# A change to a kernel

A Trainium2 kernel in raw Bass. Each change is traced through the code before it is run; then its result is given, and at the end why.

## The inputs

From the reference program:

~~~python
D_MODEL = 1024
BATCH = 1
SEQ = 1024
DEPTH = 1
N_META = 16
SSM_WIDTH = 1024
SSM_GROUP = 16
SSM_GROUPS = SSM_WIDTH // SSM_GROUP
SSM_STATE = 64
DT_MIN = 1e-3
DT_MAX = 1e-1
HGRN_WIDTH = 1024
HGRN_HEAD_DIM = 128
HGRN_HEADS = HGRN_WIDTH // HGRN_HEAD_DIM
HGRN_CHUNK = 16
D_FF = 2816
CONV_WIDTH = 3
EPS = 1e-6
IN_COLS = SSM_WIDTH + 4 * HGRN_WIDTH + 2 * D_MODEL
DEPTH_2 = 2
GRID_W = 64
CTX_LEN = 256
POOL_WINDOWS = (2, 4, 8, 16)
POOL_GROUPS = len(POOL_WINDOWS)
POOL_GROUP_DIM = D_MODEL // 8
POOL_WIDTH = POOL_GROUPS * POOL_GROUP_DIM
SGU_HEADS = 4
SGU_HEAD_DIM = D_MODEL // 8
SGU_WIDTH = SGU_HEADS * SGU_HEAD_DIM
CHUNK = 128
AB_IN = 2 * POOL_WIDTH + 3 * SGU_WIDTH
AB_MIX = POOL_WIDTH + SGU_WIDTH
FNET_HEADS = 4
FNET_HEAD_DIM = D_MODEL // 8
FNET_WIDTH = FNET_HEADS * FNET_HEAD_DIM
MLA_HEADS = 8
QK_NOPE = 64
QK_ROPE = 32
V_DIM = 64
Q_LORA = D_MODEL // 4
KV_LORA = D_MODEL // 8
MLA_WIDTH = MLA_HEADS * V_DIM
CD_MIX = FNET_WIDTH + MLA_WIDTH
Q_BLOCK = 128
def setup_inputs(seed=0):
    out = dict(first_inputs(seed))
    for name, value in second_inputs(seed + 1).items():
        if name != "x":
            out[name + "_2"] = value
    return out
def setup_inputs(seed=0):
    import zlib
    import numpy as np
    out = dict(_drawn_inputs(seed))
    spreads = {}
    factors = {'mix_norm_g': 3.55,
     'ssm_lambda_re': 64.0,
     'ssm_lambda_im': 3.138,
     'ssm_log_dt': 3.21,
     'ssm_b_re': 4.493,
     'ssm_b_im': 4.443,
     'ssm_c_re': 4.468,
     'ssm_c_im': 4.458,
     'hgrn_norm_g': 8.0,
     'ffn_norm_g': 4.077,
     'conv_b': 7.816,
     'final_norm_g': 2.891,
     'ctx_2': 8.0,
     'c_ctx_2': 8.0,
     'ab_b_mod_2': 8.0,
     'ab_pool_scale_2': 8.0,
     'ab_sgu_b_2': 8.0,
     'ab_ln_b_2': 5.548,
     'cd_b_mod_2': 8.0,
     'cd_q_norm_2': 8.0,
     'cd_kv_norm_2': 8.0,
     'cd_w_q_up_2': 8.0,
     'cd_w_kv_up_2': 4.381,
     'cd_ln_b_2': 5.703,
     'cd_fnet_w_2': 2.93}
    for name, (base, spread) in spreads.items():
        noise = np.random.default_rng([zlib.crc32(name.encode()), seed]).standard_normal(out[name].shape)
        drawn = base * np.exp(spread * noise) if base else spread * noise
        out[name] = __import__('jax').numpy.asarray(drawn.astype(out[name].dtype))
    for name, factor in factors.items():
        out[name] = (out[name] * factor).astype(out[name].dtype)
    return out
~~~

## The kernel

This version passes the check below. Parts that the changes do not touch are left out, as marked.

~~~python
from contextlib import ExitStack, contextmanager
import numpy as np
import concourse.bass as bass
from concourse import mybir
F32 = mybir.dt.float32
F32R = mybir.dt.float32r
ACT = mybir.ActivationFunctionType
ALU = mybir.AluOpType
AX = mybir.AxisListType
P = 128
D = 1024
DT = D // P
SEQ, META = 1024, 16
# ... lines 14 to 25 left out
CTX = 256
T2 = SEQ + CTX
ALPHA = 4.0 ** 0.25
POOLS = (2, 4, 8, 16)
NH, NOPE, ROPE, VD = 8, 64, 32, 64
# ... lines 31 to 53 left out
    def sb(self, name, shape, dt=F32):
        return self.ctx.enter_context(self.nc.sbuf_tensor(f"{self.name}_{name}", list(shape), dt))
# ... lines 56 to 66 left out
class Chain:
    def __init__(self, eng, sem, n=0):
        self.eng, self.sem, self.n = eng, sem, n
    def inc(self, ins):
        ins.then_inc(self.sem, 1)
        self.n = self.n + 1
        return self.n
    def do(self, ins):
        self.eng.wait_ge(self.sem, self.inc(ins))
# ... lines 76 to 83 left out
    mm = None
    for b, c0, w in pieces(n):
# ... lines 86 to 92 left out
def dense(nc, name, weights, mt, kt, x, n, epi, sides=(), side_at=None, store=None, extra=None, steps=(0, 0),
# ... lines 94 to 96 left out
    with Phase(nc, name) as ph:
# ... lines 98 to 116 left out
        e.ph, e.side, e.out, e.ps, e.n, e.cols = ph, side, [o[:, 0:n] for o in out], ps, n, slice(first, first + n)
# ... lines 118 to 122 left out
        with nc.Block() as block:
# ... lines 124 to 168 left out
            def _(act):
                ch = Chain(act, act_step)
                def high(m, j, i):
                    if not (warm and isinstance(i, int) and i == 0):
                        act.wait_ge(w_landed[j], 16 * (i + 1) - early)
                    act.activation(wh[j][:, :], stage[j], ACT.Copy).then_inc(high_ready, 1)
# ... lines 175 to 241 left out
def inverse_root(act, out, mean_square, eps, scale, sem, n=0):
    act.activation(out, mean_square, ACT.Ln, bias=eps, scale=scale).then_inc(sem, 1)
    act.wait_ge(sem, n + 1)
    act.activation(out, out, ACT.Exp, scale=-0.5).then_inc(sem, 1)
def prepare_input(nc, c, x_in, x, acc):
    with Phase(nc, "pre") as ph:
# ... lines 248 to 251 left out
        squared, used, step = ph.sem("squared"), ph.sem("used"), ph.sem("step")
        with nc.Block() as block:
# ... lines 254 to 267 left out
            def _(dve):
                ch = Chain(dve, step)
                for m in range(DT):
# ... lines 271 to 276 left out
                    else:
                        ins = dve.tensor_tensor(acc[:, :], acc[:, :], s[m % 2][:, :], ALU.add)
                    ins.then_inc(used, 1)
                    dve.wait_ge(used, m + 1)
def epi_scale_store(scale):
    def epi(e):
        def act(eng, m, j, i, ch):
            pass
        def dve(eng, m, j, i, ch):
# ... lines 286 to 288 left out
            else:
                ins = eng.tensor_tensor(o, pview(e.ps[j], e.n), sview(scale[:, e.cols], e.n), ALU.mult)
# ... lines 291 to 361 left out
def hgrn(nc, c, t, pin, x, mod):
# ... lines 363 to 372 left out
    with Phase(nc, "hgrn") as ph:
# ... lines 374 to 385 left out
        S = ph.sb("S", (P, NC, P))
# ... lines 387 to 396 left out
        af, ab = ph.sem("scalar_front"), ph.sem("scalar_back")
# ... lines 398 to 407 left out
        with nc.Block() as block:
            @block.sync
            def _(sp):
# ... lines 411 to 426 left out
                def o_next(h):
                    sp.wait_ge(ab, AB.at(h, "silu"))
# ... lines 429 to 453 left out
            def _(act):
# ... lines 455 to 460 left out
                def exponentials(h, j):
                    act.wait_ge(vf, VF.at(h, "g_b"))
                    act.activation(e1[:, :], fp[:, :], ACT.Exp).then_inc(af, 1)
                    act.activation(e2[:, :], fp[:, :], ACT.Exp, scale=-1.0).then_inc(af, 1)
                    act.activation(gg[j][:, 0:CP], gx[:, 0:CP], ACT.Exp).then_inc(af, 1)
                def v_rows(h):
                    act.wait_ge(pf, PF.at(h, "v_turned"))
                    act.activation(vt[:, 0:8, :].rearrange("p b x -> p (b x)"), flat[:, 0:1024], ACT.Copy)
                    act.activation(vt[0:CH, 8, :], flat[0:CH, 1024:1152], ACT.Copy).then_inc(af, 1)
                def k_rows(h):
# ... lines 471 to 475 left out
                    ins.then_inc(ab, 1)
                def step(h, j, last):
# ... lines 478 to 484 left out
                    act.activation(so[:, :], og[:, :], ACT.Silu).then_inc(ab, 1)
                    act.activation(warm[:, :], c["eps"][:, :], ACT.Exp)
                    act.wait_ge(pb, PB.at(h, "out"))
                    act.activation(square[:, :], po[:, 0:T1], ACT.Square).then_inc(ab, 1)
                    act.activation(raw[:, :], po[:, 0:T1], ACT.Copy).then_inc(ab, 1)
# ... lines 490 to 504 left out
            def _(pe):
# ... lines 506 to 527 left out
                def step(h, j, last):
# ... lines 529 to 534 left out
                    pe.wait_ge(ab, AB.at(h, "k_rows"))
# ... lines 536 to 559 left out
                    pe.wait_ge(ab, AB.at(h, "raw"))
# ... lines 561 to 565 left out
                    if not last:
                        pe.wait_ge(ab, AB.at(h, "log_square"))
# ... lines 568 to 573 left out
            def _(dve):
# ... lines 575 to 599 left out
                def step(h, j, last):
# ... lines 601 to 626 left out
                    dve.wait_ge(ab, AB.at(h, "root"))
# ... lines 628 to 646 left out
def split_y(nc, yc, yt, x):
    with Phase(nc, "split_y") as ph:
# ... lines 649 to 652 left out
        moved, moved_high, step = ph.sem("moved"), ph.sem("moved_high"), ph.sem("step")
        with nc.Block() as block:
# ... lines 655 to 668 left out
            def _(act):
                for m in range(DT):
                    act.wait_ge(landed[m % 2], 16 * (m // 2 + 1))
                    if m >= 2:
                        act.wait_ge(stored[m % 2], 16 * (m // 2))
                        act.wait_ge(step, m - 1)
                    act.activation(b[m % 2][:, :].rearrange("p (c t) -> p c t", t=TAU),
                                   a[m % 2][:, :].rearrange("p (t c) -> p c t", t=TAU), ACT.Copy).then_inc(moved, 1)
                    act.wait_ge(moved, m + 1)
                    act.activation(x[0][:, m, :], b[m % 2][:, :], ACT.Copy).then_inc(moved_high, 1)
            @block.vector
            def _(dve):
                for m in range(DT):
                    dve.wait_ge(moved_high, m + 1)
                    dve.tensor_tensor(x[1][:, m, :], b[m % 2][:, :], x[0][:, m, :].bitcast(F32),
                                      ALU.subtract).then_inc(step, 1)
def s5(nc, c, t, pin, up, yc):
    NP, NQ = NPAIR, 8
    with Phase(nc, "s5") as outer:
# ... lines 688 to 694 left out
        with Phase(nc, "s5w") as ph:
# ... lines 696 to 699 left out
            th, kk, r, ab, co, si, mag = (small(n) for n in ("th", "kk", "r", "ab", "co", "si", "mag"))
# ... lines 701 to 712 left out
            landed, step, sc = ph.sem("landed"), ph.sem("vector_step"), ph.sem("scalar_step")
# ... lines 714 to 721 left out
            with nc.Block() as block:
# ... lines 723 to 741 left out
                def _(act):
                    act.wait_ge(landed, 16 * len(loads))
                    act.activation(dt[:, :], dt[:, :], ACT.Exp).then_inc(sc, 1)
                    act.wait_ge(step, 2)
                    act.activation(mag[:, :], x1[:, :], ACT.Exp).then_inc(sc, 1)
                    act.wait_ge(step, 11)
                    act.activation(si[:, :], r[:, :], ACT.Sin).then_inc(sc, 1)
                    act.activation(co[:, :], ab[:, :], ACT.Sin).then_inc(sc, 1)
                    for m in range(DT):
# ... lines 751 to 753 left out
                        act.activation(after[m % 2].rearrange("p (t c) -> p c t", t=TAU),
                                       before[m % 2].rearrange("p (c t) -> p c t", t=TAU), ACT.Copy).then_inc(moved, 1)
                    act.wait_ge(b_ready, 1)
                    for b, v in zip(bb, (b_re, b_im)):
                        act.activation(b[0:SS, :, SG:2 * SG], v[0:SS, :, :], ACT.Copy).then_inc(spread, 1)
                        act.activation(b[SS:P, :, 3 * SG:4 * SG], v[SS:P, :, :], ACT.Copy).then_inc(spread, 1)
                    act.wait_ge(w_ready, 1)
                    for n in range(16):
                        act.wait_ge(turned, n + 1)
                        part, q = divmod(n, 8)
                        act.activation(win[:, part, 4 * q:4 * q + 4, :].rearrange("p a b -> p (a b)"),
                                       pst[:, n % 4, :], ACT.Copy).then_inc(turned_out, 1)
# ... lines 766 to 774 left out
                def _(dve):
# ... lines 776 to 786 left out
                    src = th
                    for part in (6.28125, 0.0019350051879882812, 3.019915981956752e-07):
                        ch.do(dve.scalar_tensor_tensor(out=r[:, :], in0=kk[:, :], scalar=-part, in1=src[:, :],
                                                       op0=ALU.mult, op1=ALU.add))
                        src = r
# ... lines 792 to 899 left out
        with Phase(nc, "s5m") as ph:
# ... lines 901 to 907 left out
            step, zeroed = ph.sem("vector_step"), ph.sem("zeroed")
# ... lines 909 to 914 left out
            with nc.Block() as block:
                @block.sync
                def _(sp):
                    for n in range(rounds):
                        for par in range(2):
                            sp.wait_ge(gelu, NT * (2 * n + par + 1))
                            for k in range(TAU):
                                dst = rows[k][:, 2 * NQ * n + par:2 * NQ * (n + 1):2, :]
                                sp.dma_start(dst, yv[SG * k:SG * k + SG, par, :, :]).then_inc(stored[par], 16)
# ... lines 924 to 980 left out
                def _(dve):
                    ch = Chain(dve, step)
                    tt = dve.tensor_tensor
                    def turns(n):
# ... lines 985 to 1006 left out
                    def turned_back(n):
                        for trip, (a, b) in enumerate(trips):
# ... lines 1009 to 1020 left out
                            dve.wait_ge(step, ch.n)
# ... lines 1022 to 1086 left out
def epi_gated_residual(mod, n):
    def epi(e):
        scaled = [e.ph.sb(f"scaled{j}", (P, n)) for j in range(2)]
        scaled_ready = e.ph.sem("scaled_ready")
        def act(eng, m, j, i, ch):
            eng.wait_ge(e.side_landed[0][j], 16 * (i + 1))
            eng.activation(scaled[j][:, :], e.side[0][j][:, :], ACT.Copy, scale=ALPHA).then_inc(scaled_ready, 1)
        def dve(eng, m, j, i, ch):
            eng.wait_ge(scaled_ready, m + 1)
            for s, (a, b) in enumerate(((0, SEQ), (SEQ, n))[:1 if n == SEQ else 2]):
                ins = eng.scalar_tensor_tensor(out=e.out[j][:, a:b], in0=e.ps[j][:, a:b],
# ... lines 1098 to 1104 left out
def modulate(act, sem, done, mod, m, x, v, h, n):
    for s, (a, b) in enumerate(((0, SEQ), (SEQ, n))):
        act.activation(h[:, a:b], v[:, a:b], ACT.Identity, bias=mod[:, m, s:s + 1],
                       scale=mod[:, DT + m, s:s + 1]).then_inc(sem, 1)
    act.wait_ge(sem, done + 2)
    act.activation(x[0][:, m, :], h[:, :], ACT.Copy).then_inc(sem, 1)
# ... lines 1111 to 1160 left out
def layer_norm(nc, name, c, vd, n, g, b, out, mod=None, x=None):
    with Phase(nc, name) as ph:
# ... lines 1163 to 1171 left out
        step, done, stored = ph.sem("step"), ph.sem("done"), ph.sem("stored")
        with nc.Block() as block:
# ... lines 1174 to 1182 left out
            def _(pe):
# ... lines 1184 to 1189 left out
                for m in range(DT):
                    pe.wait_ge(squared, m + 1)
                    for bk, c0, w in pieces(n):
                        mm = pe.matmul(pq[:, 512 * bk:512 * bk + w], c["ones"][:, :], sq[m % 2][:, c0:c0 + w],
# ... lines 1194 to 1196 left out
            def _(act):
                act.wait_ge(summed, 1)
                act.activation(mean[:, :], ps[:, 0:n], ACT.Copy, scale=1.0 / D).then_inc(summed, 1)
# ... lines 1200 to 1206 left out
                for m in range(DT if x is not None else 0):
# ... lines 1208 to 1212 left out
            def _(dve):
                ch = Chain(dve, step)
# ... lines 1215 to 1220 left out
                for m in range(DT + 1):
# ... lines 1222 to 1225 left out
                    if m and x is not None:
# ... lines 1227 to 1230 left out
def pool_and_gate(nc, c, t, z, x):
    NCK = T2 // P
    PAD, W = 8, 8 + SEQ + 16 + CTX + 8
    with Phase(nc, "mixer") as ph:
        a, ga, inv = ph.sb("a", (P, T2)), ph.sb("ga", (P, T2)), ph.sb("inv", (P, T2))
        pad = ph.sb("pad", (P, W))
        s = [ph.sb(f"s{k}", (P, W)) for k in range(4)]
        d, sga = ph.sb("d", (P, T2)), ph.sb("silu_a", (P, T2))
        pw, scale = ph.sb("pool_w", (P, 4, P)), ph.sb("pool_scale", (P, 4))
        u, v, gb = ph.sb("u", (P, T2)), ph.sb("v", (P, T2)), ph.sb("gb", (P, T2))
# ... lines 1241 to 1243 left out
        f, sgb = ph.sb("f", (P, NCK, P)), ph.sb("silu_b", (P, T2))
# ... lines 1245 to 1250 left out
        step, zeroed, rooted = ph.sem("step"), ph.sem("zeroed"), ph.sem("rooted")
# ... lines 1252 to 1254 left out
        seqs = ((PAD, 0, SEQ), (PAD + SEQ + 16, SEQ, CTX))
        with nc.Block() as block:
            @block.sync
            def _(sp):
                for dst, n in ((pw, "pool_w"), (scale, "pool_scale"), (sw, "sgu_w"), (sb_, "sgu_b")):
                    sp.dma_start(dst[:], t[n]).then_inc(small, 16)
# ... lines 1261 to 1278 left out
            def _(act):
                for g in range(4):
                    act.wait_ge(stats, g + 1)
                    act.activation(root[:, :], mv[:, :, 1], ACT.Sqrt, bias=c["eps"][:, 0:1]).then_inc(rooted, 1)
# ... lines 1283 to 1291 left out
            def _(pe):
                def turn(g):
# ... lines 1294 to 1296 left out
                    for b in range(NCK):
                        mm = pe.transpose(pt[:, P * b:P * b + P], v[:, P * b:P * b + P], c["ident"][:, :])
# ... lines 1299 to 1301 left out
                for g in range(4):
                    pe.wait_ge(diffed, g + 1)
                    for bk, c0, w in pieces(T2):
                        mm = pe.matmul(ps[:, c0:c0 + w], pw[:, g, :], d[:, c0:c0 + w], start=True, stop=True)
# ... lines 1306 to 1313 left out
            def _(dve):
                ch = Chain(dve, step)
# ... lines 1316 to 1320 left out
                for g in range(4):
                    dve.wait_ge(turned, g + 1)
                    for b in range(NCK):
                        ch.inc(dve.bn_stats(st[:, b, :], pt[:, P * b:P * b + P]))
                    dve.wait_ge(step, ch.n)
                    for b in range(NCK):
                        ch.inc(dve.bn_aggr(mv[:, b, :], st[:, b, :]))
                    dve.wait_ge(step, ch.n)
                    dve.sem_inc(stats, 1)
                    dve.wait_ge(a_in, 32 * (g + 1))
                    for p0, c0, n in seqs:
                        ch.inc(dve.tensor_copy(pad[:, p0:p0 + n], a[:, c0:c0 + n]))
                    dve.wait_ge(step, ch.n)
# ... lines 1334 to 1338 left out
                    for p0, c0, n in seqs:
                        ch.inc(tt(d[:, c0:c0 + n], s[g][:, p0:p0 + n], inv[:, c0:c0 + n], ALU.mult))
                    dve.wait_ge(step, ch.n)
# ... lines 1342 to 1345 left out
                    for b in range(NCK):
                        ch.inc(dve.tensor_scalar(vt[:, b, :], pt[:, P * b:P * b + P], mv[:, b, 0:1],
                                                 root[:, b:b + 1], ALU.subtract, ALU.mult))
                    dve.wait_ge(step, ch.n)
# ... lines 1350 to 1352 left out
                    ch.do(dve.scalar_tensor_tensor(out=d[:, :], in0=ps[:, 0:T2], scalar=scale[:, g:g + 1],
# ... lines 1354 to 1357 left out
                    ch.do(tt(f[:, :, :], pt[:, 0:T2].rearrange("p (a b) -> p a b", b=P),
# ... lines 1359 to 1366 left out
def fourier(nc, c, t, z, x):
    LT, HT = SEQ // P, SEQ // P // 2
    with Phase(nc, "fnet") as ph:
# ... lines 1370 to 1383 left out
        silu, step, done = ph.sem("silu"), ph.sem("step"), ph.sem("done")
        folded = ph.sem("folded")
        with nc.Block() as block:
# ... lines 1387 to 1436 left out
            def _(act):
                for h in range(4):
                    for b in range(4):
# ... lines 1440 to 1442 left out
                        act.activation(pq[h % 2][:, 2 * b:2 * b + 2, :].rearrange("p a b -> p (a b)"), p1[:, b, :],
                                       ACT.Copy).then_inc(first_out, 1)
# ... lines 1445 to 1450 left out
            def _(dve):
                ch = Chain(dve, step)
# ... lines 1453 to 1473 left out
class Places:
    def __init__(self, names):
        self.place = {n: k for k, n in enumerate(names)}
    def __getitem__(self, name):
        return self.place[name]
    def count(self, names):
        mine = {n: k + 1 for k, n in enumerate(sorted(names, key=self.place.get))}
        return mine
def attend(nc, c, t, z, zk, x):
    QT, NKT = QL // P, T2 // P
    KD, HALF = NOPE + ROPE, SEQ // 2
    NS = NH * 4
    A, B = slice(NOPE, NOPE + ROPE), slice(NOPE + ROPE, P)
    scale = float(KD) ** -0.5
# ... lines 1488 to 1491 left out
        return ((("q", h + 1, 0), ("q", h + 1, 1)), (("k", h + 1, 0), ("k", h + 1, 1)), (("k", h + 1, 2),), ())[j]
    def turned_at(s):
        return tuple(("t", s - 1, i) for i in range(5)) if 1 <= s <= NS else ()
    first = tuple(("q", 0, b) for b in range(2)) + tuple(("k", 0, b) for b in range(3))
    values = tuple(("v", b) for b in range(NKT))
    names = first
# ... lines 1498 to 1505 stand in the diff
            return None, ()
        return k // 2, ((0, 1), (2, 3, 4))[k % 2]
    with Phase(nc, "attn") as ph:
        cq, ckv = ph.sb("cq", (P, QT, SEQ)), ph.sb("ckv", (P, T2))
        turn = ph.sb("turn", (P, T2))
        wq, wk, wv = ph.sb("wq", (P, QT, NH, P)), ph.sb("wk", (P, NH, NOPE)), ph.sb("wv", (P, NH * VD))
        qn, kn = ph.sb("q_norm", (P, QT)), ph.sb("kv_norm", (P, 1))
        V = ph.sb("values", (P, NKT, NH * VD))
# ... lines 1514 to 1520 stand in the diff
        mx, nb = ph.sb("max", (P, 2 * NS)), ph.sb("negated_max", (P, 2 * NS))
        sm, ri = ph.sb("sum", (P, 2 * NS)), ph.sb("inverse_sum", (P, 2 * NS))
        spare = [PT[j][:, :, :].rearrange("p a b -> p (a b)") for j in range(2)]
        kr, krt, sqk, rk = (spare[0][:, T2 * k:T2 * (k + 1)] for k in range(4))
        sq = [spare[1][:, SEQ * k:SEQ * (k + 1)] for k in range(QT)]
        root = spare[1][:, QT * SEQ:(QT + 1) * SEQ]
        pS = ph.ps("scores", (P, 2560))
# ... lines 1528 to 1532 left out
        full, act_freed, dve_freed = ph.sem("ring_full"), ph.sem("ring_freed_by_scalar"), ph.sem("ring_freed_by_vector")
        highs, lows, turned = ph.sem("highs"), ph.sem("lows"), ph.sem("rope_rows")
        scored, biased, exped, inverted, normal = (ph.sem(n) for n in ("scored", "biased", "exped", "inverted",
                                                                       "normalised"))
        v_made, y_full, y_moved, y_added = (ph.sem(n) for n in ("values_made", "y_full", "y_moved", "y_added"))
        gated, y_high, y_low, step = (ph.sem(n) for n in ("gated", "y_high", "y_low", "step"))
        def wait_free(pe, name):
            u = ring[name]
            if u >= 2:
                before = names[u - 2]
                if before in by_act:
                    pe.wait_ge(act_freed, by_act[before])
                else:
                    pe.wait_ge(dve_freed, by_dve[before])
            return pt[u % 2]
        HL = Order("q0", "rope0", "q1", "rope1", "k0", "k1", "k2")
        with nc.Block() as block:
            @block.sync
            def _(sp):
                for dst, src in ((cq[:, 0, :], z[8]), (cq[:, 1, :], z[9]), (ckv[:, :], zk[0]), (qn[:, :], t["q_norm"]),
                                 (kn[:, :], t["kv_norm"])):
                    sp.dma_start(dst, src).then_inc(landed[0], 16)
                for dst, src in ((kr, zk[1]), (turn[:, :], t["rope"]), (wq[:, :, :, :], t["w_q_up"]),
                                 (wk[:, :, :], t["w_k_up"]), (wv[:, :], t["w_v_up"])):
                    sp.dma_start(dst, src).then_inc(landed[1], 16)
# ... lines 1558 to 1560 left out
            def _(pe):
                def make(n):
# ... lines 1563 to 1566 left out
                    elif n[0] == "q":
# ... lines 1568 to 1571 left out
                    else:
                        _, h, b = n
                        c0, w = 512 * b, min(512, T2 - 512 * b)
                        mm = pe.matmul(o[0:NOPE, 0:w], wk[:, h, :], ckv[:, c0:c0 + w], start=True, stop=True)
                    mm.then_inc(full, 1)
                def scores(h, q, out, k0, w):
                    j = h % 2
                    q0 = P * q
                    for n, (a, b) in enumerate(((qh, kh), (ql, kh), (qh, kl))):
# ... lines 1581 to 1583 left out
                def pair_scores(s):
# ... lines 1585 to 1589 left out
                    if s:
                        pe.wait_ge(exped, 2 * s - 1)
                    scores(h, 2 * j, pS[:, 0:512], 0, 512)
                    scores(h, 2 * j, pS[:, 512:1024], 512, 512)
                    if s:
                        pe.wait_ge(exped, 2 * s)
                    scores(h, 2 * j, pS[:, 1024:1280], SEQ, CTX)
                    scores(h, 2 * j + 1, pS[:, 1280:1536], SEQ, CTX).then_inc(scored, 1)
                    scores(h, 2 * j + 1, pS[:, 1536:2048], 0, 512)
                    scores(h, 2 * j + 1, pS[:, 2048:2560], 512, 512).then_inc(scored, 1)
# ... lines 1600 to 1613 stand in the diff
                    for p in pairs:
                        if p == 0:
                            if H == 0:
                                pe.wait_ge(v_made, NKT)
# ... lines 1618 to 1625 stand in the diff
                                           start=p == 0, stop=p == 4, skip_group_check=True)
                        if p == 4:
                            mm.then_inc(y_full, 1)
                pe.wait_ge(squared, 3)
                for b, c0, w in pieces(SEQ):
                    for k in range(QT):
                        pe.matmul(pS[:, c0:c0 + w], c["ones"][:, :], sq[k][:, c0:c0 + w], start=k == 0,
                                  stop=k == QT - 1)
                for b, c0, w in pieces(T2):
                    mm = pe.matmul(pS[:, SEQ + c0:SEQ + c0 + w], c["ones"][:, :], sqk[:, c0:c0 + w], start=True,
# ... lines 1636 to 1638 left out
                pe.wait_ge(landed[1], 80)
                for n in first:
                    make(n)
                for s in range(NS + 3):
                    if s < NS:
                        pair_scores(s)
                    H, pairs = sums_at(s)
# ... lines 1646 to 1659 stand in the diff
            def _(act):
                def move(n):
                    act.wait_ge(full, ring[n] + 1)
                    o = pt[ring[n] % 2]
                    if n[0] == "v":
                        act.activation(V[:, n[1], :], o[:, :], ACT.Copy).then_inc(act_freed, 1)
# ... lines 1666 to 1675 stand in the diff
                    if kind == "q":
                        at = slice(HALF * b, HALF * (b + 1))
                        act.activation(qh[h % 2][0:NOPE, at], o[0:NOPE, :], ACT.Copy).then_inc(highs, 1)
                        act.wait_ge(turned, 2 * h + b + 1)
                        act.activation(qh[h % 2][A, at], r1[A, :], ACT.Copy).then_inc(highs, 1)
                    else:
                        c0, w = 512 * b, min(512, T2 - 512 * b)
                        act.activation(kh[h % 2][0:NOPE, c0:c0 + w], o[0:NOPE, 0:w], ACT.Copy).then_inc(highs, 1)
# ... lines 1684 to 1691 left out
                inverse_root(act, root[:, :], pS[:, 0:SEQ], c["eps"][:, 0:1], 1.0 / QL, rooted)
                inverse_root(act, rk[:, :], pS[:, SEQ:SEQ + T2], c["eps"][:, 0:1], 1.0 / KVL, rooted, 2)
                act.wait_ge(kr_done, 1)
                for j in range(2):
                    act.activation(kh[j][A, :], kr[A, :], ACT.Copy).then_inc(kr_high, 1)
                for n in first:
                    high(n)
                for s in range(NS + 3):
                    if s == 0:
# ... lines 1701 to 1717 stand in the diff
                    if 4 in pairs:
                        h = H // 2
                        act.wait_ge(y_full, H + 1)
                        if H:
                            act.wait_ge(y_added, H)
                        src, dst = (slice(VD, P), slice(0, VD)) if h % 2 == 0 else (slice(0, VD), slice(VD, P))
                        act.activation(ytmp[dst, :], pY[src, :], ACT.Copy).then_inc(y_moved, 1)
                        if h % 2:
# ... lines 1726 to 1728 left out
                            act.activation(x[0][:, h // 2, at], yp[:, at], ACT.Copy).then_inc(y_high, 1)
            @block.vector
            def _(dve):
                ch = Chain(dve, step)
                tt = dve.tensor_tensor
                def move(n):
                    dve.wait_ge(full, ring[n] + 1)
                    o = pt[ring[n] % 2]
                    if n[0] == "v":
                        dve.tensor_copy(V[:, n[1], :], o[:, :]).then_inc(dve_freed, 1)
# ... lines 1739 to 1748 stand in the diff
                    if kind == "q":
                        at = slice(HALF * b, HALF * (b + 1))
                        dve.wait_ge(full, ring[n] + 1)
                        if h or b:
                            dve.wait_ge(lows, HL.at(h if b else h - 1, "rope0" if b else "rope1"))
                        ch.inc(tt(r2[A, :], o[B, :], turn[B, at], ALU.mult))
                        ch.do(tt(r1[A, :], o[A, :], turn[A, at], ALU.mult))
# ... lines 1756 to 1761 left out
                        dve.sem_inc(dve_freed, 1)
# ... lines 1763 to 1765 left out
                    else:
                        c0, w = 512 * b, min(512, T2 - 512 * b)
                        dve.wait_ge(highs, HL.at(h, "k0") + b)
                        tt(kl[j][0:NOPE, c0:c0 + w], o[0:NOPE, 0:w], kh[j][0:NOPE, c0:c0 + w].bitcast(F32),
                           ALU.subtract).then_inc(lows, 1)
                        dve.wait_ge(lows, HL.at(h, "k0") + b)
                        dve.sem_inc(dve_freed, 1)
                dve.wait_ge(landed[0], 80)
                dve.wait_ge(landed[1], 80)
                ch.inc(tt(krt[A, :], kr[B, :], turn[B, :], ALU.mult))
# ... lines 1776 to 1785 left out
                for j in range(2):
                    tt(kl[j][A, :], kr[A, :], kh[j][A, :].bitcast(F32), ALU.subtract).then_inc(kr_low, 1)
                for n in first:
                    low(n)
                for s in range(NS + 3):
                    if s < NS:
# ... lines 1792 to 1801 stand in the diff
                                move(n)
                        dve.wait_ge(act_freed, by_act[("v", NKT - 2)])
                        dve.wait_ge(dve_freed, by_dve[("v", NKT - 1)])
                        dve.sem_inc(v_made, NKT)
                    for n in turned_at(s):
                        if n in by_dve:
                            move(n)
                    if s < NS:
                        dve.wait_ge(exped, 2 * s + 2)
                        dve.reciprocal(ri[:, 2 * s:2 * s + 2], sm[:, 2 * s:2 * s + 2]).then_inc(inverted, 1)
                    for n in made_at(s):
                        low(n)
                    H, pairs = sums_at(s)
                    if 4 in pairs:
# ... lines 1816 to 1824 left out
                            dve.wait_ge(y_high, e + 1)
                            tt(x[1][:, h // 2, at], yp[:, at], x[0][:, h // 2, at].bitcast(F32),
                               ALU.subtract).then_inc(y_low, 1)
            @block.gpsimd
            def _(pool):
                for s in range(NS + 3):
                    if s < NS:
# ... lines 1832 to 1838 stand in the diff
                        h = H // 2
                        at = slice(HALF * (H % 2), HALF * (H % 2 + 1))
                        pool.wait_ge(y_added, H + 1)
                        pool.tensor_tensor(yp[:, at], yp[:, at], dg[:, h // 2, at], ALU.mult).then_inc(gated, 1)
def setup(nc, ph, t, c):
    shapes = {"ident": (P, P), "mix_g": (P, DT), "ffn_g": (P, DT),
              "final_g": (P, DT), "hgrn_g": (P, 1), "ab_g": (P, DT), "ab_b": (P, DT), "cd_g": (P, DT),
# ... lines 1846 to 1850 left out
    with Phase(nc, "setup") as s:
        m, e0, e1 = (s.sb(n, (P, HH)) for n in ("m", "e0", "e1"))
        landed, step, ex = s.sem("landed"), s.sem("step"), s.sem("exponentials")
        with nc.Block() as block:
# ... lines 1855 to 1860 left out
            def _(dve):
                ch = Chain(dve, step)
# ... lines 1863 to 1867 left out
                ch.inc(dve.tensor_tensor(e0[:, :], l0, m[:, :], ALU.subtract))
                ch.inc(dve.tensor_tensor(e1[:, :], l1, m[:, :], ALU.subtract))
# ... lines 1870 to 1875 left out
            def _(act):
                act.wait_ge(step, 3)
                act.activation(e0[:, :], e0[:, :], ACT.Exp).then_inc(ex, 1)
                act.activation(e1[:, :], e1[:, :], ACT.Exp).then_inc(ex, 1)
def build(nc, t):
    def scratch(name, tiles, n):
        return nc.dram_tensor(name, (tiles, P, n), F32, kind="Internal").ap()
# ... lines 1883 to 1908 left out
    with Phase(nc, "first_norms") as norms:
# ... lines 1910 to 1913 left out
        with Phase(nc, "first") as outer:
# ... lines 1915 to 1928 left out
            f0, last = 0, 2
            for n, k in enumerate((8, 8, 6)):
# ... lines 1931 to 1934 left out
                epi, steps = epi_residual() if n < last else epi_residual_norm(None, None, rms)
                dense(nc, f"down{n}", t[f"w_down{n}"], DT, k, xa, SEQ, epi, sides=(t["h"],), side_at=own, first=META,
                      store=lambda m: t["h"][m], steps=steps, stage=stage, warm=True,
                      following=t["w_up"][2 * (f0 + k):] if n < last else None)
                f0 += k
        t["x1"], t["x2"] = scratch("x1", DT, T2), scratch("x2", DT, T2)
        t["v"], t["abz"] = scratch("v", DT, T2), scratch("abz", 20, T2)
        t["v_out"] = scratch("v_out", DT, SEQ)
        t["cdz"], t["cdk"] = scratch("cdz", 14, SEQ), scratch("cdk", 2, T2)
        with Phase(nc, "abx") as inner:
            xa = pair(inner, "operand", DT, T2)
# ... lines 1946 to 1948 left out
            dense(nc, "ab_in", t["ab_w_in"], 20, DT, xa, T2, epi, store=lambda m: t["abz"][m], steps=steps)
    with Phase(nc, "abm") as inner:
        xb = pair(inner, "operand", DT, T2)
        pool_and_gate(nc, c, t, t["abz"], xb)
        epi, steps = epi_gated_residual(mod, T2)
        dense(nc, "ab_out", t["ab_w_out"], DT, DT, xb, T2, epi, sides=(t["x1"],), side_at=own,
              store=lambda m: t["v"][m], steps=steps)
    with Phase(nc, "cdx") as inner:
        xa = pair(inner, "operand", DT, T2)
        stage = [inner.sb(f"weights{j}", (P, DT * P)) for j in range(2)]
        layer_norm(nc, "ab_norm", c, t["v"], T2, c["ab_g"], c["ab_b"], t["x2"], mod2, xa)
# ... lines 1960 to 1963 left out
        dense(nc, "cd_kv", t["cd_w_kv"], 2, DT, xa, T2, epi, store=lambda m: t["cdk"][m], steps=steps,
# ... lines 1965 to 1981 left out
def layout(a):
# ... lines 1983 to 1995 left out
    def pairs(v, lead):
        v = np.asarray(v).reshape((NPAIR, 2, SS) + lead)
        return np.ascontiguousarray(np.moveaxis(v, 0, 2)).reshape((P, NPAIR) + lead)
    o["lam_re"], o["lam_im"] = pairs(a["ssm_lambda_re"][0], ()), pairs(a["ssm_lambda_im"][0], ())
    o["log_dt"] = pairs(np.broadcast_to(a["ssm_log_dt"][0][:, None], (G, SS)), ())
    o["b_re"], o["b_im"] = pairs(a["ssm_b_re"][0], (SG,)), pairs(a["ssm_b_im"][0], (SG,))
    o["c_re"], o["c_im"] = (pairs(a[n][0].transpose(0, 2, 1), (SG,)) for n in ("ssm_c_re", "ssm_c_im"))
    d = a["ssm_d"][0].reshape(NPAIR, 2, SG).transpose(1, 2, 0)
    o["ssm_d"] = np.ascontiguousarray(np.broadcast_to(d[:, None], (2, 2, SG, NPAIR))).reshape(SS, NPAIR)
    ctx = a["ctx_2"][0].T.reshape(DT, P, CTX)
# ... lines 2006 to 2010 left out
    for n, (r0, r1) in enumerate(((0, 1024), (1024, 2048), (2048, FF))):
        o[f"w_down{n}"] = weight_tiles(a["w_down"][0][r0:r1])
    o["cond"] = np.ascontiguousarray(np.stack([columns(a["c_2"][0]), columns(a["c_ctx_2"])], -1))
    o["w_mod"] = np.concatenate([weight_tiles(a[f"{n}_w_mod_2"][0]) for n in ("ab", "cd")])
    o["b_mod"] = np.concatenate([columns(a[f"{n}_b_mod_2"][0]) for n in ("ab", "cd")], 1)
    for n in ("ab", "cd"):
# ... lines 2017 to 2022 left out
    for w in POOLS:
        row = []
        for n in (SEQ, CTX):
# ... lines 2026 to 2046 left out
    rope = np.zeros((P, T2), f)
# ... lines 2048 to 2058 left out
    o["ident"] = np.eye(P, dtype=f)
# ... lines 2060 to 2075 left out
~~~

## The check

Each version is built for the chip and then run in the instruction-level simulator with its race detector on. The run must end, and the outputs must be finite and agree with the reference within bounds. A version can fail by a data race, a semaphore race, a deadlock, NaN or inf, wrong values, a read of memory that it has not written, or a refusal by the build. The simulator fills memory that was never written with NaN and refuses most reads of bytes that still belong to an earlier tile. The race detector takes semaphore waits and drains, with what follows from them, as order. Queue order serves between TensorE's matmuls and transposes, except in the row-tile case below; on another engine it does not order a compute instruction's write after an earlier compute instruction's read, whatever the distance. It also counts as data races, when nothing orders them, two engines on one PSUM bank and 32-partition quadrant, reads included; two matmuls from different row tiles of one tiling mode into one bank and quadrant; and two Pool instructions in which different Q7 cores both read or both write the same 16 partitions, the cores being counted from each operand's start partition. A wait on an engine's compute instruction covers its earlier compute instructions. Most reads of SBUF or PSUM bytes last written under another tensor's name are refused, padding included.

## Change 1, to the kernel above

~~~diff
--- before.py
+++ after.py
@@ -1498,8 +1498,20 @@
     for s in range(NS + 1):
         names += (values if s == 0 else turned_at(s)) + made_at(s)
     ring = Places(names)
-    by_act = ring.count([n for n in names if n[0] == "v" and n[1] % 2 == 0 or n[0] == "t" and n[2] < 2])
+    by_act = ring.count([n for n in names if n[0] == "v" and n[1] % 2 == 0 or n[0] == "t" and n[2] > 2])
     by_dve = ring.count([n for n in names if n not in by_act])
+    def unit(i):
+        if i == 2:
+            return [(ab, k) for ab in range(2) for k in (8, 9)]
+        return [(i // 3, 4 * (i % 3) + k) for k in range(4)]
+    def unit_rows(o, PT, n):
+        _, s, i = n
+        c0 = 256 * (s % 2)
+        if i == 2:
+            return (PT[:, 8:10, c0:c0 + 256].rearrange("p k (a x) -> p k a x", a=2),
+                    o.rearrange("p (a k x) -> p k a x", a=2, k=2))
+        c0, k = c0 + P * (i // 3), 4 * (i % 3)
+        return PT[:, k:k + 4, c0:c0 + P], o.rearrange("p (k x) -> p k x", k=4)
     def sums_at(s):
         k = s - 3
         if k < 0 or k // 2 >= 2 * NH:
@@ -1514,7 +1526,7 @@
         qh, ql = ([ph.sb(f"{n}{j}", (P, SEQ), F32R) for j in range(2)] for n in ("query_high", "query_low"))
         kh, kl = ([ph.sb(f"{n}{j}", (P, T2), F32R) for j in range(2)] for n in ("key_high", "key_low"))
         r1, r2 = ph.sb("turned_cos", (P, HALF)), ph.sb("turned_sin", (P, HALF))
-        pr = [ph.sb(f"probs{j}", (P, T2)) for j in range(3)]
+        pr = [ph.sb(f"probs{j}", (P, T2)) for j in range(4)]
         PT = [ph.sb(f"turned_probs{j}", (P, NKT, HALF)) for j in range(2)]
         yp, ytmp = ph.sb("attended", (P, SEQ)), ph.sb("odd_keys", (P, HALF))
         dg = ph.sb("gate", (P, 4, SEQ))
@@ -1600,14 +1612,11 @@
                 def turn_probs(n):
                     _, s, i = n
                     o = wait_free(pe, n)
-                    for kk in range(2):
-                        k = 2 * i + kk
-                        for ab in range(2):
-                            if kk == 0 and i == 0:
-                                pe.wait_ge(normal, 2 * s + ab + 1)
-                            c0 = P * k if ab == 0 else (CTX + P * k if k < 8 else P * (k - 8))
-                            mm = pe.transpose(o[:, 256 * kk + P * ab:256 * kk + P * ab + P],
-                                              pr[(2 * s + ab) % 3][:, c0:c0 + P], c["ident"][:, :])
+                    for g, (ab, k) in enumerate(unit(i)):
+                        if i in (0, 2) and g % 2 == 0:
+                            pe.wait_ge(normal, 2 * s + ab + 1)
+                        c0 = P * k if ab == 0 else (CTX + P * k if k < 8 else P * (k - 8))
+                        mm = pe.transpose(o[:, P * g:P * g + P], pr[(2 * s + ab) % 4][:, c0:c0 + P], c["ident"][:, :])
                     mm.then_inc(full, 1)
                 def value_sums(H, pairs):
                     h = H // 2
@@ -1618,8 +1627,8 @@
                             if H:
                                 pe.wait_ge(y_added, H)
                             last = ("t", 2 * H + 1, 4)
-                            pe.wait_ge(dve_freed, by_dve[last])
-                            pe.wait_ge(act_freed, by_act[("t", 2 * H + 1, 1)])
+                            pe.wait_ge(act_freed, by_act[last])
+                            pe.wait_ge(dve_freed, by_dve[("t", 2 * H + 1, 2)])
                         for g in range(2):
                             k = 2 * p + g
                             mm = pe.matmul(pY[VD * g:VD * (g + 1), :], V[:, k, VD * h:VD * (h + 1)], PT[H % 2][:, k, :],
@@ -1646,14 +1655,17 @@
                     if s == 0:
                         for n in values:
                             make(n)
-                    for n in turned_at(s):
+                    turns = turned_at(s)
+                    for n in turns[0:2]:
                         turn_probs(n)
-                        if n[2] % 2 and H is not None:
-                            value_sums(H, pairs[n[2] // 2:n[2] // 2 + 1])
-                    if s <= NS and H is not None:
+                    if H is not None:
+                        value_sums(H, pairs[0:2])
+                    for n in turns[2:4]:
+                        turn_probs(n)
+                    if H is not None:
                         value_sums(H, pairs[2:])
-                    elif H is not None:
-                        value_sums(H, pairs)
+                    for n in turns[4:]:
+                        turn_probs(n)
                     for n in made_at(s):
                         make(n)
             @block.scalar
@@ -1666,10 +1678,10 @@
                     else:
                         _, s, i = n
                         H = s // 2
-                        if s % 2 == 0 and i == 0 and H >= 2:
+                        if s % 2 == 0 and i == 3 and H >= 2:
                             act.wait_ge(y_full, H - 1)
-                        act.activation(PT[H % 2][:, 2 * i:2 * i + 2, 256 * (s % 2):256 * (s % 2) + 256],
-                                       o[:, :].rearrange("p (a b) -> p a b", a=2), ACT.Copy).then_inc(act_freed, 1)
+                        dst, src = unit_rows(o, PT[H % 2], n)
+                        act.activation(dst, src, ACT.Copy).then_inc(act_freed, 1)
                 def high(n):
                     act.wait_ge(full, ring[n] + 1)
                     o, (kind, h, b) = pt[ring[n] % 2], n
@@ -1701,17 +1713,17 @@
                         for n in values:
                             if n in by_act:
                                 move(n)
+                    if s < NS:
+                        for ab in range(2):
+                            i = 2 * s + ab
+                            act.wait_ge(biased, i + 1)
+                            if i >= 4:
+                                act.wait_ge(full, ring[("t", (i - 4) // 2, 4)] + 1)
+                            act.activation(pr[i % 4][:, :], pS[:, T2 * ab:T2 * (ab + 1)], ACT.Exp, scale=scale,
+                                           bias=nb[:, i:i + 1], accum_out=sm[:, i:i + 1]).then_inc(exped, 1)
                     for n in turned_at(s):
                         if n in by_act:
                             move(n)
-                    if s < NS:
-                        for ab in range(2):
-                            i = 2 * s + ab
-                            act.wait_ge(biased, s + 1)
-                            if i >= 3:
-                                act.wait_ge(full, ring[("t", (i - 3) // 2, 4)] + 1)
-                            act.activation(pr[i % 3][:, :], pS[:, T2 * ab:T2 * (ab + 1)], ACT.Exp, scale=scale,
-                                           bias=nb[:, i:i + 1], accum_out=sm[:, i:i + 1]).then_inc(exped, 1)
                     for n in made_at(s):
                         high(n)
                     H, pairs = sums_at(s)
@@ -1739,10 +1751,10 @@
                     else:
                         _, s, i = n
                         H = s // 2
-                        if s % 2 == 0 and i == 2 and H >= 2:
+                        if s % 2 == 0 and i == 0 and H >= 2:
                             dve.wait_ge(y_full, H - 1)
-                        dve.tensor_copy(PT[H % 2][:, 2 * i:2 * i + 2, 256 * (s % 2):256 * (s % 2) + 256],
-                                        o[:, :].rearrange("p (a b) -> p a b", a=2)).then_inc(dve_freed, 1)
+                        dst, src = unit_rows(o, PT[H % 2], n)
+                        dve.tensor_copy(dst, src).then_inc(dve_freed, 1)
                 def low(n):
                     o, (kind, h, b) = pt[ring[n] % 2], n
                     j = h % 2
@@ -1792,10 +1804,8 @@
                         for ab in range(2):
                             i = 2 * s + ab
                             dve.wait_ge(scored, i + 1)
-                            ch.inc(dve.tensor_reduce(mx[:, i:i + 1], pS[:, T2 * ab:T2 * (ab + 1)], AX.X, ALU.max))
-                        dve.wait_ge(step, ch.n)
-                        dve.tensor_scalar(nb[:, 2 * s:2 * s + 2], mx[:, 2 * s:2 * s + 2], -scale, None,
-                                          ALU.mult).then_inc(biased, 1)
+                            ch.do(dve.tensor_reduce(mx[:, i:i + 1], pS[:, T2 * ab:T2 * (ab + 1)], AX.X, ALU.max))
+                            dve.tensor_scalar(nb[:, i:i + 1], mx[:, i:i + 1], -scale, None, ALU.mult).then_inc(biased, 1)
                     if s == 0:
                         for n in values:
                             if n in by_dve:
@@ -1832,7 +1842,7 @@
                         for ab in range(2):
                             i = 2 * s + ab
                             pool.wait_ge(inverted, s + 1)
-                            pool.tensor_scalar(pr[i % 3][:, :], pr[i % 3][:, :], ri[:, i:i + 1], 1.0, ALU.mult,
+                            pool.tensor_scalar(pr[i % 4][:, :], pr[i % 4][:, :], ri[:, i:i + 1], 1.0, ALU.mult,
                                                ALU.mult).then_inc(normal, 1)
                     H, pairs = sums_at(s)
                     if 4 in pairs and (H // 2) % 2:
~~~

### Trace

1. Hunks, in order.
 - `by_act` now takes `t` units 3 and 4, so `by_dve` takes 0, 1 and 2. `unit` and `unit_rows` are new.
 - `pr` grows from three buffers to four of (P, 1280) fp32.
 - `turn_probs` uses a new block order, new `normal` waits and `% 4`.
 - `value_sums` waits on new last units.
 - The PE loop runs turns 0-1, sums, turns 2-3, sums, turn 4.
 - ACT `move`: the `y_full` guard moves to i == 3, with a new destination and source.
 - ACT loop: the exponentials come before the moves, `biased` is awaited as i + 1, and the `full` guard runs from i >= 4.
 - DVE `move`: the guard moves to i == 0.
 - DVE loop: `biased` is incremented once per half instead of once per pair.
 - Pool: `% 4`.

2. Block mapping. `unit(0)` is ab 0, k 0-3. `unit(1)` is ab 0, k 4-7. `unit(2)` is (0,8),(0,9),(1,8),(1,9). `unit(3)` and `unit(4)` are ab 1, k 0-3 and 4-7. All 20 blocks appear once. For i = 2, block g sits at 256a + 128k of `o`, and "p (a k x) -> p k a x" reads just that; the destination is `PT[:, 8 + k, c0 + 128a + x]`. For i = 3, `c0 + P * (i // 3)` gives c0 + 128 and k starts at 0. Source and destination counts agree: 2x2x128 and 4x128. The values land where the sums read them.

3. `o.rearrange` is applied to `pt[...]` without a slice. The definition of `pt` is left out, so whether it is a handle or an access pattern cannot be settled from the printed lines. No refusal is claimed.

4. Does each transpose have its `normal`? Unit 0 waits 2s + 1, and unit 1 follows it on PE. Unit 2 waits 2s + 1 at g = 0 and 2s + 2 at g = 2. Units 3 and 4 follow. With i = 2s + ab, Pool has normalised i when `normal` reaches i + 1, so every read is covered.

5. Reuse of `pr`. Exponential i overwrites the buffer of i - 4, last read by the turns of pair s - 2. The wait is `ring[("t", (i - 4) // 2, 4)] + 1`: for i = 4 and 5 this is t(0,4), and for i = 63 it is t(29,4). Unit 4 is the last turn of its pair on PE, and a wait covers the earlier ones. Pool's in-place write came before those turns through `normal`. The four slots close.

6. Reuse of `PT`. Pair H' = H + 2 starts turning at s = 2H' + 1. DVE's first unit is 0 and ACT's first is 3; both guards ask `y_full >= H' - 1`. That increment comes in PE step 2H', one step earlier. Both engines are guarded on their first write.

7. `value_sums` for H starts at s = 2H + 3. It waits `act_freed` for t(2H+1,4) and `dve_freed` for t(2H+1,2), the last unit of each engine, both moved in step 2H + 2. At s = 33 and 34 `turns` is empty, so pairs[0:2] and pairs[2:] still cover (0,1) and (2,3,4). `y_full` is incremented 16 times as before.

8. Deadlock? In step s ACT needs `biased` 2s + 1, thus a reduce, thus `scored`, thus PE having finished the makes of step s - 1. Those need frees that ACT and DVE gave in step s - 1. PE's turn 2 needs unit 0 freed by DVE, turns 3 and 4 need units 1 and 2 freed by DVE, and the next made unit needs unit 3 freed by ACT after its exponentials. DVE moves units 0-2 before it waits `exped` 2s + 2. At s = 0 ACT moves its values first, needing only PE's makes. No cycle is found.

9. Space. The added `pr` is 5120 bytes per partition. The printed tensors of `attend` come to about 177,152 bytes plus small norms. The size of `x` and the constants are left out, so the total cannot be formed.

10. The split of `biased`. Removed: `dve.wait_ge(step, ch.n)` after both reduces, then one `tensor_scalar` raising `biased` once per s. ACT used to wait `biased >= s + 1`, so both DVE reads of `pS` had ended before either exponential. Now each ab reduces, waits its own step through `ch.do`, and writes `nb[:, i:i + 1]`. The bias itself is ordered: the reduce is complete before the scale, and `biased >= i + 1` covers column i.

11. What else did the removed wait order? `pS` is 2560 fp32, five 2 KiB banks. Half 0 is columns 0-1279: banks 0, 1 and the first 256 columns of bank 2. Half 1 is columns 1280-2559: the last 256 columns of bank 2, then banks 3 and 4. Matmuls fill 1024:1280 and 1280:1536, and the other pieces are whole 512-column groups, so 1024-1535 is one bank.

12. Trip s = 0. PE writes 0:1536 and raises `scored` to 1, then 1536:2560 and raises it to 2. DVE reduces `pS[:, 0:1280]` and raises `biased` to 1. ACT waits `biased >= 1`, has no `full` guard (i = 0), and reads `pS[:, 0:1280]`, bank 2 included. DVE meanwhile waits only `scored >= 2` and reduces `pS[:, 1280:2560]`, bank 2 again, on the same 128 partitions. Does something order them? DVE's `exped` wait comes only after both reduces and the moves. ACT's wait for `biased >= 2` stands after the issue of the first exponential. Neither read is ordered before the other.

13. Middle trip s = 10: exponential 20 waits `biased >= 21` and `full` for t(8,4); reduce 21 waits `scored >= 22`. The last trip, s = 31, has 62 against 63. The same pair is unordered each time. The Trainium skill's PSUM page says ScalarE and VectorE reading one bank and quadrant together is a collision, disjoint columns included.

14. Is PE's early refill also affected? Writing 0:1024 after `exped` 2s - 1 touches banks 0 and 1, while exponential ab = 1 reads banks 2-4. Bank 2 is written only after `exped` 2s. That part holds.

15. Weighing. The arithmetic, slots, frees and guards of the regrouping hold. The fault is the overlap in bank 2 of `pS`, between ACT's exponential of half 0 and DVE's reduce of half 1, unordered from the first s on. It only reads, so values need not be wrong in the simulator, but the race detector counts it. The unseen `pt` type and the space total remain lesser build risks. The forecast is a data race by PSUM bank conflict.

Verdict before the run: it fails with a data race (chance of passing: 5 in 100).

### Result

The version failed with a data race.

~~~text
PsumBankConflict: PSUM bank conflict (core 0): Activation READ(attn_scores) and the earlier DVE READ(attn_scores) both use PSUM bank 2, partitions 0-31, and nothing orders them: the earlier instruction is DVE instruction #1981 and engine Activation is only synchronized with DVE instructions through #1980.
Prior Instruction I-14221 : DVE TensorReduce wait:S[attn_scored]>=4 out=[dt.float32@attn_max_set+3:[[64, 128], [1, 1]]] in=[dt.float32@attn_scores_set+1280:[[2560, 128], [1, 1280]]] op=AluOpType.max axis=AxisListType.X  update:S[attn_step]++1
Current Instruction I-13627 : ACT Activation wait:S[attn_biased]>=3 out=[dt.float32@attn_probs2_set:[[1280, 128], [1, 1280]], dt.float32@attn_sum_set+2:[[64, 128], [1, 1]]] in=[dt.float32@attn_scores_set:[[2560, 128], [1, 1280]], dt.float32@attn_negated_max_set+2:[[64, 128], [1, 1]], 0.10206207261596575, 0] func=ActivationFunctionType.Exp  update:S[attn_exped]++1
~~~

## Trying a fix

Steps 11 to 13 of the trace found this fault. The message shows it at s = 1: the DVE reduce of ab = 1, waiting `scored` >= 4 at column 1280 (#1981), against ACT's exponential 2, waiting `biased` >= 3. Both read bank 2; ACT has to wait for 4.

~~~diff
--- before.py
+++ after.py
@@ -1717,5 +1717,5 @@
                         for ab in range(2):
                             i = 2 * s + ab
-                            act.wait_ge(biased, i + 1)
+                            act.wait_ge(biased, 2 * s + 2)
                             if i >= 4:
                                 act.wait_ge(full, ring[("t", (i - 4) // 2, 4)] + 1)
~~~

`biased` reaches 2s + 2 only after `ch.do` has awaited the second reduce, so both reads end before either exponential. Both reduces need only `scored`, so no cycle arises; making DVE wait for `exped` instead would deadlock over the values at s = 0. The next increment follows DVE's wait for `exped` 2s + 2. Space and counts stay. The remaining risk is a second fault in the regrouped turns, hidden until now. Chance of passing: 90 in 100.

The patched version passed the check.

The run confirms that the patched line cures the conflict; the patched version was not run on a chip. It gives up the overlap of half 0's exponential with half 1's reduce: `biased` still rises per half, but both waits ask for the pair. "ACT has to wait for 4" is too strong: from s = 1 the second reduce could wait for `exped` 2s + 1 instead, which no run tested.

## Why change 1 failed

The check counts as a data race two engines that read one bank and quadrant in no order. The Trainium skill's PSUM page reports `PSUM_COLLISION` for two engines on one bank and quadrant at the same time, reads and disjoint columns included, and mostly wrong data for colliding readers. Before the change one `tensor_scalar` after both reduces raised `biased`, so ACT's wait covered both reads. A chip would be harmed if the reads overlap in time (not run).

The trace in hindsight. The forecast of the trace was right, decided by steps 11 and 13.

Step 12 is false for s = 0: "Neither read is ordered before the other". There the Activation queue first moves the even values. v4's `full` comes after PE made v3, which needed v1 freed by DVE, after both reduces. Step 15's "unordered from the first s on" falls with it: the first unordered pair is at s = 1.

The results settle the doubts of steps 3 and 9: the kernel built, so `pt` took the rearrange and the space sufficed. Both rested on left-out lines. The patched version's pass bears out the regrouping that steps 2 and 4 to 8 accepted.

To carry over. When one semaphore step per pair is split into one per half, check whether two engines can then touch one PSUM bank and 32-partition quadrant in no order. Then follow transitive waits, such as ring frees, before naming the first unordered trip.
